# A change to a kernel

A Trainium2 kernel in raw Bass. Each change is traced through the code before it is run; then its result is given, and at the end why.

## The inputs

From the reference program:

~~~python
D_MODEL = 1024
BATCH = 1
SEQ = 1024
DEPTH = 1
HEAD_DIM = 64
HEADS_PER_GROUP = 4
DILATION_GROUPS = ((128, 1), (512, 4), (2048, 16))
N_GROUPS = len(DILATION_GROUPS)
ATTN_WIDTH = N_GROUPS * HEADS_PER_GROUP * HEAD_DIM
ATTN_OUT = HEADS_PER_GROUP * HEAD_DIM
ROPE_THETA = 500000.0
ROPE_DIM = HEAD_DIM // 4
NEG_BIG = -1e30
HYENA_WIDTH = D_MODEL // 2
HYENA_ORDER = 2
HYENA_EMB = 33
HYENA_BANDS = (HYENA_EMB - 1) // 2
HYENA_FILTER_HIDDEN = 64
HYENA_SHORT = 3
HYENA_DECAY_SHORT_PCT = 0.3
HYENA_DECAY_LONG_PCT = 1.5
HYENA_DECAY_TARGET = 1e-2
HYENA_FILTER_INIT = 0.05
PEER_HEADS = 8
PEER_NKEYS = 128
PEER_EXPERTS = PEER_NKEYS * PEER_NKEYS
PEER_KEY_DIM = 128
PEER_TOPK = 16
PEER_CHUNK = 128
N_BRANCH = 2
IN_WIDTH = (HYENA_ORDER + 1) * HYENA_WIDTH + 3 * ATTN_WIDTH + N_BRANCH * D_MODEL
DN_ALPHA = (2.0 * DEPTH) ** 0.25
DN_BETA = (8.0 * DEPTH) ** -0.25
ADA_INIT = 0.2
LN_EPS = 1e-5
kernel_name = 'hybrid_hyena_dilated_attn_peer_encoder'
def setup_inputs(seed: int = 0) -> dict:
    key = jax.random.key(seed)
    ks = jax.random.split(key, 32)
    f32 = jnp.float32
    def nrm(k, shape, scale):
        return jax.random.normal(k, shape, f32) * scale
    L, D, HW, HFH = DEPTH, D_MODEL, HYENA_WIDTH, HYENA_FILTER_HIDDEN
    return {
        'x': nrm(ks[0], (BATCH, SEQ, D), 1.0),
        'c': nrm(ks[1], (BATCH, D), 1.0),
        'positions': jnp.broadcast_to(jnp.arange(SEQ, dtype=jnp.int32)[None, :], (BATCH, SEQ)),
        'w_ada': nrm(ks[2], (L, D, 6 * D), ADA_INIT * D ** -0.5),
        'b_ada': nrm(ks[3], (L, 6 * D), 0.02),
        'w_in': nrm(ks[4], (L, D, IN_WIDTH), D ** -0.5),
        'hy_conv_w': nrm(ks[5], (L, HYENA_SHORT, 3 * HW), HYENA_SHORT ** -0.5),
        'hy_conv_b': nrm(ks[6], (L, 3 * HW), 0.02),
        'hy_f1_w': nrm(ks[7], (L, HYENA_EMB, HFH), HYENA_EMB ** -0.5),
        'hy_f1_b': nrm(ks[8], (L, HFH), 0.1),
        'hy_f1_freq': 1.0 + nrm(ks[9], (L, HFH), 0.01),
        'hy_f2_w': nrm(ks[10], (L, HFH, HFH), HFH ** -0.5),
        'hy_f2_b': nrm(ks[11], (L, HFH), 0.1),
        'hy_f2_freq': 1.0 + nrm(ks[12], (L, HFH), 0.01),
        'hy_f3_w': nrm(ks[13], (L, HFH, 2 * HYENA_ORDER * HW), HYENA_FILTER_INIT * HFH ** -0.5),
        'hy_bias': nrm(ks[14], (L, HYENA_ORDER, HW), 1.0),
        'w_branch_hyena': nrm(ks[15], (L, HW, D), HW ** -0.5),
        'w_branch_attn': nrm(ks[16], (L, ATTN_OUT, D), ATTN_OUT ** -0.5),
        'w_out': nrm(ks[17], (L, D, D), DN_BETA * D ** -0.5),
        'ln1_g': 1.0 + nrm(ks[18], (L, D), 0.01),
        'ln1_b': nrm(ks[19], (L, D), 0.01),
        'peer_wq': nrm(ks[20], (L, D, PEER_HEADS * 2 * PEER_KEY_DIM), D ** -0.5),
        'peer_keys': nrm(ks[21], (L, PEER_HEADS, 2, PEER_NKEYS, PEER_KEY_DIM), PEER_KEY_DIM ** -0.5),
        'peer_u': nrm(ks[22], (L, PEER_EXPERTS, D), D ** -0.5),
        'peer_v': nrm(ks[23], (L, PEER_EXPERTS, D), DN_BETA),
        'ln2_g': 1.0 + nrm(ks[24], (L, D), 0.01),
        'ln2_b': nrm(ks[25], (L, D), 0.01),
    }
def setup_inputs(seed=0):
    import zlib
    import numpy as np
    out = dict(_drawn_inputs(seed))
    spreads = {}
    factors = {'hy_f1_freq': 7.466, 'hy_f2_freq': 7.204, 'ln2_g': 5.715, 'ln2_b': 5.61}
    for name, (base, spread) in spreads.items():
        noise = np.random.default_rng([zlib.crc32(name.encode()), seed]).standard_normal(out[name].shape)
        drawn = base * np.exp(spread * noise) if base else spread * noise
        out[name] = jnp.asarray(drawn.astype(out[name].dtype))
    for name, factor in factors.items():
        out[name] = (out[name] * factor).astype(out[name].dtype)
    return out
~~~

## The kernel

This version passes the check below. Parts that the changes do not touch are left out, as marked.

~~~python
import math
from contextlib import ExitStack
import numpy as np
import concourse.bass as bass
from concourse import mybir
F32 = mybir.dt.float32
F32R = mybir.dt.float32r
F16 = mybir.dt.float16
I32 = mybir.dt.int32
U32 = mybir.dt.uint32
ALU = mybir.AluOpType
ACT = mybir.ActivationFunctionType
AX = mybir.AxisListType.X
P = 128
SEQ = 1024
D = 1024
KT = D // P
# ... lines 18 to 20 left out
HD = 64
SLOTS = 4
ROPE = 8
PH = 8
NK = 128
TOPK = 16
# ... lines 27 to 32 left out
QC = 384
MAGIC = 1.5 * 2.0 ** 23
TWO_PI = (6.28125, 0.0019340515136718750, 1.2556659146443102e-06)
class Chain:
    def __init__(self, eng, sem):
        self.eng, self.sem, self.base, self.n = eng, sem, 0, 0
    def link(self, ins, K=None):
        self.n += 1
        ins.then_inc(self.sem, 1)
        if K is None:
            self.eng.wait_ge(self.sem, self.base + self.n)
        else:
            hold(self.eng, K, self.sem, self.base + self.n)
# ... lines 46 to 48 left out
    def done(self, times):
        assert self.n == self.per, (self.n, self.per)
        self.base, self.n = self.start + times * self.per, 0
def hold(eng, K, sem, value):
    eng.wait_ge(sem, value)
    eng.sem_inc(K["passed"], 1)
# ... lines 55 to 77 left out
        chain.link(v.scalar_tensor_tensor(out=x, in0=turns, scalar=-part, in1=x, op0=ALU.mult, op1=ALU.add))
# ... lines 79 to 83 left out
    ctx = ExitStack()
# ... lines 85 to 184 left out
def stage_spectra(nc, S, K, T):
    ctx = ExitStack()
    with ctx:
# ... lines 188 to 202 left out
        near_ok, far_ok, stored = sem("near_ok"), sem("far_ok"), sem("stored")
# ... lines 204 to 374 left out
def stage_qkv(nc, S, K, T):
    ctx = ExitStack()
    with ctx:
# ... lines 378 to 387 left out
        rows = flat[:, 0:4 * QC].rearrange("p (a b) -> p a b", b=QC)
# ... lines 389 to 395 left out
        stored = [sem(f"stored{k}") for k in range(4)]
# ... lines 397 to 440 left out
        def _(pe):
# ... lines 442 to 445 left out
            def turn(i):
                pe.wait_ge(act_q, i + 1)
                pe.wait_ge(rot, i + 1)
                if i >= 4:
                    hold(pe, K, t_out, i - 3)
                for a in range(3):
                    last = nc.tensor.transpose(tps[:, i % 4, a * P:(a + 1) * P], rows[:, i % 4, a * P:(a + 1) * P], K["ident"][:, :])
                last.then_inc(t_mm, 1)
# ... lines 454 to 606 left out
def stage_mix(nc, S, K, T):
    ctx = ExitStack()
    with ctx:
# ... lines 610 to 624 left out
        weight, both = sb("weight", [P, 32]), sb("both", [P, HD])
# ... lines 626 to 654 left out
        beside, m = [], len(lead)
# ... lines 656 to 733 left out
        def _(pe):
# ... lines 735 to 745 left out
            def scores(n):
                if n:
                    hold(pe, K, s_used, n)
                if n < NEAR:
                    t = n // 2
                    for e in range(2):
                        rows = slice(HD * e, HD * e + HD)
# ... lines 753 to 758 left out
                rows = slice(HD * (hs % 2), HD * (hs % 2) + HD)
# ... lines 760 to 765 left out
            def turn(n):
                hold(pe, K, p_ok, n + 1)
                if n:
                    hold(pe, K, t_act, n)
                    hold(pe, K, t_dve, n)
                if n % SLOTS == 2 and n > NEAR + SLOTS:
                    hold(pe, K, yt_ok, (n - NEAR) // SLOTS)
                for i in range(width(n) // P):
                    last = nc.tensor.transpose(tps[:, i // 2, i % 2 * P:(i % 2 + 1) * P], prob[:, i * P:(i + 1) * P], K["ident"][:, :])
                last.then_inc(t_mm, 1)
# ... lines 776 to 981 left out
def stage_hyena(nc, S, K, T):
    ctx = ExitStack()
    with ctx:
# ... lines 985 to 1056 left out
        def _(pe):
            def turn(o, tt):
                for c in range(4):
                    last = nc.tensor.transpose(turned(tt)[:, c * P:(c + 1) * P],
                                               parity(yh[c])[:, tt // FT, (tt % FT) * P:(tt % FT + 1) * P], K["ident"][:, :])
                last.then_inc(tp, 1)
# ... lines 1063 to 1194 left out
    ctx = ExitStack()
# ... lines 1196 to 1305 left out
    ch.link(v.scalar_tensor_tensor(out=row, in0=row, scalar=stats[:, 12:13], in1=gain, op0=ALU.subtract, op1=ALU.mult))
    return v.scalar_tensor_tensor(out=row, in0=row, scalar=stats[:, 15:16], in1=base, op0=ALU.mult, op1=ALU.add)
def stage_out(nc, S, K, T):
    ctx = ExitStack()
    with ctx:
# ... lines 1311 to 1314 left out
        ln = sb("ln", [P, 2, D])
        x, row = sb("x", [P, 2, D]), sb("row", [P, 2, D])
        stats = sb("stats", [P, 16])
# ... lines 1318 to 1320 left out
        stored = [sem(f"stored{k}") for k in range(2)]
        ln_in, m_hi, m_lo, mm, chain_s = (sem(n) for n in ("ln_in", "m_hi", "m_lo", "mm", "chain"))
        x_used, var_ok, root_ok, row_ok, turned, u_ok = (sem(n) for n in ("x_used", "var_ok", "root_ok", "row_ok", "turned", "u_ok"))
        block = ctx.enter_context(nc.Block())
        rows = lambda t, n: t.rearrange("(a p) n -> a p n", p=P)[n]
# ... lines 1326 to 1341 left out
        def _(pe):
# ... lines 1343 to 1352 left out
            def turn(n):
                s = n % 2
                pe.wait_ge(row_ok, n + 1)
                pe.wait_ge(u_ok, n + 1)
                for k in range(KT):
                    last = nc.tensor.transpose(tps[:, 2 * s + k // 4, (k % 4) * P:(k % 4 + 1) * P],
                                               row[:, s, k * P:(k + 1) * P], K["ident"][:, :])
                last.then_inc(turned, 1)
# ... lines 1361 to 1410 left out
def stage_query(nc, S, K, T):
    ctx = ExitStack()
    with ctx:
# ... lines 1414 to 1427 left out
        stored = [sem(f"stored{k}") for k in range(2)]
        keys_in, u_hi, u_lo, w_hi, w_ok, mm, q_act, q_dve, s_mm, s_act, s_dve, back_mm, back_ok = (sem(n) for n in (
            "keys_in", "u_hi", "u_lo", "w_hi", "w_ok", "mm", "q_act", "q_dve", "s_mm", "s_act", "s_dve", "back_mm", "back_ok"))
        ut, ut_h, ut_l, gelu_a = K["ut"], K["ut_h"], K["ut_l"], K["gelu_a"]
# ... lines 1432 to 1462 left out
        def _(pe):
# ... lines 1464 to 1501 left out
            def ahead(a):
# ... lines 1503 to 1514 left out
        def _(act):
# ... lines 1516 to 1549 left out
            def split(a):
                act.wait_ge(ut_in[a % 2], 16 * (a // 2 + 1))
                nc.scalar.activation(ut_h[a][:, :, :], ut[:, a % 2, :, :], ACT.Copy).then_inc(ut_hi, 1)
# ... lines 1553 to 1565 left out
            act.dma_start(S["ahead"][0], gelu_a[:, 0, :]).then_inc(K["head_stored"][0], 16)
            gelu(1)
            act.wait_ge(gelu_ok, 4)
            act.dma_start(S["ahead"][1], gelu_a[:, 1, :]).then_inc(K["head_stored"][1], 16)
            for s in range(2):
                act.wait_ge(stored[s], 16 * (HP // 2 + 1))
        @block.vector
        def _(dve):
# ... lines 1574 to 1576 left out
            for h in range(2):
                cut = slice(h * HALF, (h + 1) * HALF)
                for k in range(KT):
                    dve.wait_ge(u_hi, KT * h + k + 1)
                    v.tensor_tensor(u_l[:, k, cut], K["u2"][:, k, cut], u_h[:, k, cut].bitcast(F32), ALU.subtract).then_inc(u_lo, 1)
# ... lines 1582 to 1588 left out
            def put(s, n):
                hold(dve, K, s_mm, n + 3)
                dve.wait_ge(stored[s], 16 * (n // 2 + 1))
                v.tensor_copy(sc[:, s, EARLY:KT, :], sps[:, 2 * s + 1, :].rearrange("p (a k) -> p a k", k=NK)).then_inc(s_dve, 1)
# ... lines 1593 to 1617 left out
PICKS = PH * TOPK
AT = 7
HEAD = 2
SPLITS = 3
FIRST = HEAD + AT * KT
BESIDE = NK - FIRST
GATHERED = 2
DENSE = SEQ - GATHERED * P
DT = DENSE // P
DH = DENSE // 2
SLOTS_G = 4
# ... lines 1629 to 1641 left out
def stage_select(nc, S, K, T):
    ctx = ExitStack()
    with ctx:
        sb = lambda n, s, d=F32: ctx.enter_context(nc.sbuf_tensor("se_" + n, s, d))
        sem = lambda n: ctx.enter_context(nc.semaphore("se_" + n))
# ... lines 1647 to 1659 left out
        got = [K["big"][:, r, :] for r in (0, 1, 2, 3, 6, 7)]
# ... lines 1661 to 1664 left out
        gelu_a = K["gelu_a"]
# ... lines 1666 to 1674 left out
        act_stored = [sem(f"act_stored{k}") for k in range(2)]
# ... lines 1676 to 1689 left out
        def _(sp):
# ... lines 1691 to 1700 left out
            sp.dma_start(steps[:, :, :, :].rearrange("p a j x -> p (a j x)"), T["steps"].partition_broadcast(P)).then_inc(small, 16)
            sp.dma_start(K["iota"][:, :], T["iota"][0:NK].partition_broadcast(P)).then_inc(small, 16)
# ... lines 1703 to 1711 left out
        def _(pool):
            def low(n):
                pool.wait_ge(ut_hi, n + 1)
                nc.gpsimd.tensor_tensor(ut_l[split_of(n)][:, :, :], ut[:, n % 2, :, :], ut_h[split_of(n)][:, :, :].bitcast(F32),
                                        ALU.subtract).then_inc(ut_ok, 1)
            def fetch(q):
                if q >= SLOTS_S:
                    pool.wait_ge(dot_ok, q - SLOTS_S + 1)
                nc.gpsimd.indirect_dma_start(got[q % SLOTS_S], None, T["urows"], picked(K, q)).then_inc(got_in[q % SLOTS_S], 16)
# ... lines 1721 to 1751 left out
        def _(act):
            def split(a):
                act.wait_ge(ut_in[a % 2], 16 * (a // 2 + 1))
                if a >= SPLITS:
                    act.wait_ge(a_mm, 2 * (a - SPLITS) + 2)
                nc.scalar.activation(ut_h[split_of(a)][:, :, :], ut[:, a % 2, :, :], ACT.Copy).then_inc(ut_hi, 1)
# ... lines 1758 to 1766 left out
            for a in range(AT * KT):
# ... lines 1768 to 1770 left out
                if a >= 2:
                    act.wait_ge(act_stored[slot], 16 * (a // 2))
# ... lines 1773 to 1779 left out
                act.dma_start(S["ahead"][HEAD + a], gelu_a[:, slot, :]).then_inc(act_stored[slot], 16)
# ... lines 1781 to 1784 left out
            for s in range(2):
                act.wait_ge(act_stored[s], 16 * (AT * KT // 2))
        @block.vector
        def _(dve):
# ... lines 1789 to 1816 left out
            def tokens(n):
# ... lines 1818 to 1847 left out
                v.tensor_tensor(e[:, s, :, :], cv[:, :, :], first, ALU.subtract).then_inc(e_in, 1)
# ... lines 1849 to 1865 left out
                spread = hit[:, :, :, :].rearrange("p a j (k h) -> p (a j) k h", h=PH)
# ... lines 1867 to 1894 left out
def stage_gates(nc, S, K, T):
    ctx = ExitStack()
    with ctx:
        sb = lambda n, s, d=F32: ctx.enter_context(nc.sbuf_tensor("ga_" + n, s, d))
        sem = lambda n: ctx.enter_context(nc.semaphore("ga_" + n))
        G = 4
        TW = 48
# ... lines 1902 to 1908 left out
        more = sb("rows", [P, 2, D])
        got = [more[:, 0, :], more[:, 1, :], flat[:, NK * TW:NK * TW + D], flat[:, NK * TW + D:NK * TW + 2 * D]]
        u_h, u_l = K["u_h"], K["u_l"]
        ut, ut_h, ut_l = K["ut"], K["ut_h"], K["ut_l"]
        gelu_a = K["gelu_a"]
# ... lines 1914 to 1918 left out
        stored = [sem(f"stored{k}") for k in range(2)]
        ut_in = [sem(f"ut_in{k}") for k in range(2)]
        act_stored = [sem(f"act_stored{k}") for k in range(2)]
        got_in = [sem(f"got_in{k}") for k in range(SLOTS_G)]
# ... lines 1923 to 1928 left out
        ROWS = (GATHERED * PICKS - SOON) // TURNS
# ... lines 1930 to 1943 left out
        def _(sp):
            def load(s, n):
                sp.wait_ge(ut_ok, n + 1)
                sp.dma_start(ut[:, s, :, :], T["utab"][n + FIRST]).then_inc(ut_in[s], 16)
            for n in range(1, BESIDE):
                load(n % 2, n)
            sp.wait_ge(stored[0], 16 * PIECES * (BLOCKS // 2))
            for n in range(2):
                sp.dma_start(K["vt"][:, n, :], T["vtab"][n]).then_inc(K["vt_in"][n], 16)
                sp.dma_start(K["c"][:, n, :], S["ahead"][n]).then_inc(K["c_in"][n], 16)
            sp.wait_ge(stored[1], 16 * PIECES * (BLOCKS // 2 - 1))
# ... lines 1955 to 1958 left out
        def _(pool):
            pool.sem_inc(dot_ok, SLOTS_G)
            for q in range(ROWS * TURNS):
                pool.wait_ge(dot_ok, q + 1)
                nc.gpsimd.indirect_dma_start(got[q % SLOTS_G], None, T["urows"],
                                             picked(K, SOON + q)).then_inc(got_in[q % SLOTS_G], 16)
# ... lines 1965 to 1990 left out
        def _(act):
            act.sem_inc(act_out, 4)
            act.sem_inc(gelu_ok, 4)
            for s in range(2):
                act.sem_inc(act_stored[s], 16)
            def split(n):
                act.wait_ge(ut_in[n % 2], 16 * ((n + 1) // 2))
                if n >= SPLITS:
                    act.wait_ge(a_mm, 2 * (n - SPLITS) + 6)
                nc.scalar.activation(ut_h[split_of(n)][:, :, :], ut[:, n % 2, :, :], ACT.Copy).then_inc(ut_hi, 1)
# ... lines 2001 to 2006 left out
            def gelu(a, n, h):
                act.wait_ge(a_mm, 2 * n + h + 5)
                nc.scalar.activation(gelu_a[:, a, h * DH:(h + 1) * DH], aps[:, 2 * a + h, 0:DH], ACT.Gelu).then_inc(gelu_ok, 1)
            def store(block, lo, hi, done):
                act.dma_start(S["gates"].rearrange("i j t -> j i t")[:, lo:hi, block * TW:(block + 1) * TW],
                              wide[block % 2][:, lo:hi, :]).then_inc(done, 16)
# ... lines 2013 to 2024 left out
            for n in range(BESIDE):
                i, q, a = n // TILES, n % TILES, n % 2
                if n + 2 < BESIDE:
                    split(n + 2)
                if n == BESIDE - 1:
                    act.wait_ge(dot_ok, SLOTS_G + ROWS * TURNS)
                    nc.scalar.activation(K["dots"][:, :, :], K["dots"][:, :, :], ACT.Gelu).then_inc(coef_ok, 1)
                act.wait_ge(act_stored[a], 16 * (n // 2 + 1))
                todo = list(groups_beside(q))
# ... lines 2034 to 2037 left out
                for h in range(2):
                    gelu(a, n, h)
                    for b in (todo[:-1], todo[-1:])[h]:
                        m = GROUPS * i + b
                        if m + AHEAD < BLOCKS * BLOCK:
                            weigh(m + AHEAD)
                        if m % BLOCK == 0 and m // BLOCK >= 2:
                            hold(act, K, stored[m // BLOCK % 2], 16 * PIECES * (m // BLOCK // 2))
                        scatter_out(m)
# ... lines 2047 to 2053 stand in the diff
                    store(block, NK // PIECES * c, NK // PIECES * (c + 1), stored[block % 2])
                if BLOCKS * BLOCK - 1 in todo:
                    assert not waiting
                    act.wait_ge(act_out, BLOCKS * BLOCK + 4)
                    for c, (lo, hi) in enumerate(((0, 2), (2, 8), (8, NK))):
                        store(BLOCKS - 1, lo, hi, K["last_gates"][c])
# ... lines 2060 to 2066 stand in the diff
            ch = Chain(dve, chain_s)
            dve.sem_inc(ut_ok, 3)
            w = K["sel"][:, 2, :]
            ch.link(v.tensor_copy(iota[:, :], K["iota"][:, :]))
            ch.link(v.tensor_scalar(gs[:, 1, :], w, GATE_SCALE, None, ALU.mult))
            ch.link(v.tensor_copy(gh16[:, :], gs[:, 1, :]))
            ch.link(v.tensor_copy(gs[:, 0, :], gh16[:, :]))
            ch.link(v.tensor_tensor(gs[:, 1, :], gs[:, 1, :], gs[:, 0, :], ALU.subtract))
            v.sem_inc(shares_ok, 1)
            def one_hot(m, b):
                dve.wait_ge(mm, m + 1)
                for t in range(G):
                    at = slice(m * G + t, m * G + t + 1)
                    v.tensor_scalar(second[:, b, t, :], iota[:, :], K["sel"][:, 1, at], None, ALU.is_equal)
                    if t in BY_ACT:
                        last = v.tensor_scalar(first[:, b, 0, t, :], iota[:, :], K["sel"][:, 0, at], None, ALU.is_equal)
                        continue
# ... lines 2084 to 2087 left out
            def dot(i, j):
                k, turn = j % SLOTS_G, ROWS // SLOTS_G * i + j // SLOTS_G
                dve.wait_ge(got_in[k], 16 * (turn + 1))
# ... lines 2091 to 2094 left out
            def low(n):
                dve.wait_ge(ut_hi, n)
                v.tensor_tensor(ut_l[split_of(n)][:, :, :], ut[:, n % 2, :, :], ut_h[split_of(n)][:, :, :].bitcast(F32),
                                ALU.subtract).then_inc(ut_ok, 1)
# ... lines 2099 to 2113 left out
def stage_values(nc, S, K, T, out):
    ctx = ExitStack()
    with ctx:
        sb = lambda n, s, d=F32: ctx.enter_context(nc.sbuf_tensor("va_" + n, s, d))
        sem = lambda n: ctx.enter_context(nc.semaphore("va_" + n))
        sums = K["sums"]
        GT = 4
        NG = NK // GT
        BODY = NG - 2
        vt, wt, c = K["vt"], K["wt"], K["c"]
        vt_h, vt_l = sb("vt_h", [P, 2, GT, D], F32R), sb("vt_l", [P, 2, GT, D], F32R)
        c_h, c_l = sb("c_h", [P, 2, GT, DENSE], F32R), sb("c_l", [P, 2, GT, DENSE], F32R)
        got = sb("rows", [P, SLOTS_G, D])
# ... lines 2127 to 2133 stand in the diff
        vt_hi, vt_ok, c_ok, c_hi, c_lo, f_mm, f_ok = (sem(n) for n in ("vt_hi", "vt_ok", "c_ok", "c_hi", "c_lo", "f_mm", "f_ok"))
        group_mm, done_mm, done_ok = (sem(n) for n in ("group_mm", "done_mm", "done_ok"))
        ln_in, x1_used, var_ok, root_ok, row_ok, stored, chain_s = (sem(n) for n in (
            "ln_in", "x1_used", "var_ok", "root_ok", "row_ok", "stored", "chain"))
        stay_ok, added_ok, gain_ok, scaled_ok, last_ok = (sem(n) for n in (
            "stay_ok", "added_ok", "gain_ok", "scaled_ok", "last_ok"))
        row_used = sem("row_used")
        got_in = [sem(f"got_in{k}") for k in range(SLOTS_G)]
        block = ctx.enter_context(nc.Block())
        rows = lambda t, n: t.rearrange("(a p) n -> a p n", p=P)[n]
# ... lines 2144 to 2151 stand in the diff
            pair = tt if tt < STAY else STAY
            return fps[:, 2 * pair:2 * pair + 2, :]
        @block.sync
        def _(sp):
            def load(s, n):
                sp.wait_ge(c_lo, n + 1)
                sp.dma_start(c[:, s, :], S["ahead"][bass.ds(n, 1)][0]).then_inc(c_in[s], 16)
                sp.dma_start(wt[:, s, :], S["gates"][bass.ds(n, 1)][0]).then_inc(wt_in[s], 16)
                sp.wait_ge(vt_ok, n + 1)
                sp.dma_start(vt[:, s, :], T["vtab"][bass.ds(n, 1)][0]).then_inc(vt_in[s], 16)
            sp.wait_ge(K["last_gates"][1], 16)
            for n in range(2, 8):
                load(n % 2, n)
            sp.wait_ge(K["last_gates"][2], 16)
# ... lines 2166 to 2180 stand in the diff
                if n >= 2:
                    by_act = sum(STAYS[:n - 1])
                    if by_act:
                        pool.wait_ge(stay_ok, by_act)
                    if n - 1 - by_act:
                        pool.wait_ge(x1_used, n - 1 - by_act)
                pool.dma_start(x1[:, n % 2, :], rows(S["x1"], order[n])).then_inc(x1_in[n % 2], 16)
            pool.sem_inc(row_used, SLOTS_G)
            pool.wait_ge(c_lo, 4)
# ... lines 2190 to 2200 stand in the diff
        @block.tensor
        def _(pe):
            pe.sem_inc(group_mm, 2)
            def part(s, t, tt, h, first, last, into=None):
                return product3(nc, banks(tt if into is None else into)[:, h, :],
                                (c_h[:, s, t, tt * P:(tt + 1) * P], c_l[:, s, t, tt * P:(tt + 1) * P]),
                                (vt_h[:, s, t, half(h)], vt_l[:, s, t, half(h)]), first, last)
            def passing(s, g, j):
                pe.wait_ge(f_ok, STAY * g + j + 1)
                for h in range(2):
                    for t in range(GT):
                        last = part(s, t, STAY + j, h, t == 0, t == GT - 1)
                return last.then_inc(f_mm, 1)
            def staying(s, tt, last_group):
                for h in range(2):
                    for t in range(GT):
                        last = part(s, t, tt, h, False, last_group and t == GT - 1)
                return last
            def ready(g):
                pe.wait_ge(vt_ok, GT * g + GT + 2)
                pe.wait_ge(c_lo, GT * g + GT + 2)
            def group(s, g):
                ready(g)
                for j in range(STAY):
                    passing(s, g, j)
                    last = staying(s, j, False)
                last.then_inc(group_mm, 1)
            pe.wait_ge(f_ok, 1)
            for t in range(GT):
                pe.wait_ge(vt_ok, t + 3)
                pe.wait_ge(c_lo, t + 3)
                for tt in [STAY] + list(range(STAY - 1)):
                    for h in range(2):
                        last = part(0, t, tt, h, t == 0, tt == STAY and t == GT - 1)
                    if tt == STAY and t == GT - 1:
                        last.then_inc(f_mm, 1)
            for h in range(2):
                passing(0, 0, h + 1)
                for t in range(GT):
                    last = part(0, t, STAY - 1, h, t == 0, False)
            last.then_inc(group_mm, 1)
            group(1, 1)
            with pe.Fori(1, BODY // 2) as i:
                for s in range(2):
                    group(s, 2 * i + s)
            ready(BODY)
            pe.wait_ge(f_ok, STAY * BODY + 1)
            for h in range(2):
                for t in range(GT):
                    part(0, t, STAY, h, t == 0, False)
# ... lines 2251 to 2270 stand in the diff
                act.wait_ge(group_mm, g + 1)
                act.wait_ge(vt_in[t % 2], GT // 2 * 16 * g + 16 * (t // 2 + 1))
                nc.scalar.activation(vt_h[:, s, t, :], vt[:, t % 2, :], ACT.Copy).then_inc(vt_hi, 1)
            def split_coef(s, g, t):
                act.wait_ge(group_mm, g + 1)
                act.wait_ge(c_ok, GT * g + t + 1)
                nc.scalar.activation(c_h[:, s, t, :], c[:, t % 2, :], ACT.Copy).then_inc(c_hi, 1)
            def split(s, g, t):
                split_value(s, g, t)
                split_coef(s, g, t)
            def stay(k):
                act.wait_ge(x1_in[k % 2], 16 * (k // 2 + 1))
                nc.scalar.activation(sums[:, order[k], :], x1[:, k % 2, :], ACT.Copy, scale=ALPHA).then_inc(stay_ok, 1)
            for t in range(GT):
                split_coef(0, 0, t)
                split_value(0, 0, t)
            for t in range(GT):
                split(1, 1, t)
            with act.Fori(1, NG // 2 - 1) as i:
# ... lines 2290 to 2310 stand in the diff
        def _(dve):
            v = nc.vector
            ch = Chain(dve, chain_s)
            dve.sem_inc(c_ok, 2)
            dve.sem_inc(c_lo, 2)
            dve.sem_inc(vt_ok, 2)
            dve.sem_inc(f_ok, 1)
            def coefficients(g, t):
                r = t % 2
                count = GT // 2 * 16 * g + 16 * (t // 2 + 1)
                dve.wait_ge(c_in[r], count)
                dve.wait_ge(wt_in[r], count)
                v.tensor_tensor(c[:, r, :], c[:, r, :], wt[:, r, :], ALU.mult).then_inc(c_ok, 1)
            def coef_low(s, g, t):
                dve.wait_ge(c_hi, GT * g + t + 1)
                v.tensor_tensor(c_l[:, s, t, :], c[:, t % 2, :], c_h[:, s, t, :].bitcast(F32), ALU.subtract).then_inc(c_lo, 1)
            def value_low(s, g, t):
                dve.wait_ge(vt_hi, GT * g + t + 1)
                v.tensor_tensor(vt_l[:, s, t, :], vt[:, t % 2, :], vt_h[:, s, t, :].bitcast(F32), ALU.subtract).then_inc(vt_ok, 1)
            def wide_banks(tt):
                return banks(tt).rearrange("p a b -> p (a b)")
            def add_sums(g, j):
                hold(dve, K, f_mm, STAY * g + j + 1)
                row = sums[:, GATHERED + STAY + j, :]
                v.tensor_tensor(row, row, wide_banks(STAY), ALU.add).then_inc(f_ok, 1)
            def first_sums(j):
                dve.wait_ge(f_mm, j + 1)
                v.tensor_copy(sums[:, GATHERED + STAY + j, :], wide_banks(STAY)).then_inc(f_ok, 1)
            def take_row(q):
                k, n = q % SLOTS_G, q % GATHERED
                dve.wait_ge(got_in[k], 16 * (q // SLOTS_G + 1))
                share = coef[:, n, q // GATHERED:q // GATHERED + 1]
                if q < GATHERED:
                    v.tensor_scalar(sums[:, n, :], got[:, k, :], share, None, ALU.mult).then_inc(row_used, 1)
                    return
                hold(dve, K, row_used, q - GATHERED + 1 + SLOTS_G)
                v.scalar_tensor_tensor(out=sums[:, n, :], in0=got[:, k, :], scalar=share, in1=sums[:, n, :],
# ... lines 2348 to 2370 stand in the diff
                    coefficients(0, t)
                coef_low(0, 0, t)
# ... lines 2373 to 2378 stand in the diff
            gate2 = K["ada_row"][:, 2:4, :].rearrange("p a b -> p (a b)")
            def residual(k):
                r, tt = sums[:, order[k], :], order[k] - GATHERED
                if 0 <= tt < STAY:
                    return
                if tt >= STAY:
                    dve.wait_ge(f_ok, 1 + STAY * (BODY - 1) + tt - STAY + 1)
                ch.link(v.tensor_tensor(r, r, gate2, ALU.mult))
# ... lines 2387 to 2427 stand in the diff
        S[name] = nc.dram_tensor("scratch_" + name, shape, dt, kind="Internal").ap()
    dram("spec", (2, KT, P, 2, HW))
    dram("cm", (CM_TILES, P, SEQ))
    dram("v", (SEQ, QKV // 3))
    dram("near", (SEQ, NEAR_ROW))
    dram("ya", (P, 2, SEQ))
    dram("x1", (SEQ, D))
    dram("scores", (KT - EARLY, P, 2 * PH, NK))
    dram("gates", (NK, NK, DENSE))
    dram("ahead", (NK, P, DENSE))
    ctx = ExitStack()
    with ctx:
        K = {}
        def keep(name, shape, dt=F32):
            K[name] = ctx.enter_context(nc.sbuf_tensor("k_" + name, shape, dt))
# ... lines 2443 to 2448 stand in the diff
        keep("sin", [P, KT, ROPE])
        keep("ada_col", [P, 4 * KT])
        keep("ada_row", [P, 4, HALF])
        keep("silu", [P, KT])
        early = ExitStack()
        with early:
# ... lines 2455 to 2463 left out
            K["wada"] = early.enter_context(nc.sbuf_tensor("k_wada", [P, ADA_BUFS, 2 * D], F32))
# ... lines 2465 to 2468 left out
        with (nc.sbuf_tensor("k_u1_h", [P, KT, SEQ], F32R) as u_h, nc.sbuf_tensor("k_u1_l", [P, KT, SEQ], F32R) as u_l,
              nc.sbuf_tensor("k_qk", [P, HEADS - KT, SEQ], F32) as qk):
# ... lines 2471 to 2477 left out
        with nc.sbuf_tensor("k_wo_h", [P, KT, D], F32R) as wo_h, nc.sbuf_tensor("k_wo_l", [P, KT, D], F32R) as wo_l:
# ... lines 2479 to 2485 left out
        with nc.sbuf_tensor("k_u_h", [P, KT, SEQ], F32R) as u_h, nc.sbuf_tensor("k_u_l", [P, KT, SEQ], F32R) as u_l:
            K["u_h"], K["u_l"] = u_h, u_l
            with nc.sbuf_tensor("k_u_row", [P, GATHERED, D], F32) as u_row, nc.sbuf_tensor("k_sel", [P, 3, DENSE], F32) as sel, \
                    nc.sbuf_tensor("k_iota", [P, NK], F32) as iota:
                K["u_row"], K["iota"] = u_row, iota
                K["sel"] = sel
                with nc.sbuf_tensor("k_ut", [P, 2, KT, P], F32) as ut, \
                        nc.sbuf_tensor("k_ut_h", [P, 2, KT, P], F32R) as ut_h, \
                        nc.sbuf_tensor("k_ut_l", [P, 2, KT, P], F32R) as ut_l, \
                        nc.sbuf_tensor("k_gelu_a", [P, 2, DENSE], F32) as gelu_a:
# ... lines 2496 to 2498 left out
                    with nc.sbuf_tensor("k_kv", [P, EARLY, 2 * PH, TOPK], F32) as kv, \
                            nc.sbuf_tensor("k_ki", [P, EARLY, 2 * PH, TOPK], U32) as ki:
# ... lines 2501 to 2504 left out
                    for n in ("c_in", "wt_in", "vt_in"):
                        K[n] = [late.enter_context(nc.semaphore(f"{n}{k}")) for k in range(2)]
# ... lines 2507 to 2513 left out
def layouts(x, c, positions, w_ada, b_ada, w_in, hy_conv_w, hy_conv_b, hy_f1_w, hy_f1_b, hy_f1_freq,
# ... lines 2515 to 2535 left out
    def table_cols(a):
        both = np.stack([np.cos(a), np.sin(a)]).astype(f)
        return both.reshape(2, KT, P, a.shape[1] // P, P).transpose(3, 2, 0, 1, 4)
    def table_rows(a):
        both = np.stack([np.cos(a), np.sin(a)]).astype(f)
# ... lines 2541 to 2560 left out
    half, own = np.arange(2)[None, :, None], np.arange(P)[None, None, :]
# ... lines 2562 to 2604 left out
    arrays, T = {}, {}
# ... lines 2606 to 2608 left out
        T[name] = nc.dram_tensor("in_" + name, a.shape, mybir.dt.from_np(a.dtype), kind="ExternalInput").ap()
# ... lines 2610 to 2612 left out
~~~

## The check

Each version is built for the chip and then run in the instruction-level simulator with its race detector on. The run must end, and the outputs must be finite and agree with the reference within bounds. A version can fail by a data race, a semaphore race, a deadlock, NaN or inf, wrong values, a read of memory that it has not written, or a refusal by the build. The simulator fills memory that was never written with NaN and refuses most reads of bytes that still belong to an earlier tile.

## Change 1, to the kernel above

~~~diff
--- before.py
+++ after.py
@@ -2047,7 +2047,8 @@
                         if m % BLOCK == BLOCK - 1 and m // BLOCK < BLOCKS - 1:
                             waiting += [(m // BLOCK, c, m) for c in range(PIECES)]
                 act.wait_ge(gelu_ok, 2 * n + 6)
-                act.dma_start(S["ahead"][n + FIRST], gelu_a[:, a, :]).then_inc(act_stored[a], 16)
+                done = act_stored[a] if n < BESIDE - 1 else K["last_ahead"]
+                act.dma_start(S["ahead"][n + FIRST], gelu_a[:, a, :]).then_inc(done, 16)
                 if waiting:
                     block, c, m = waiting.pop(0)
                     act.wait_ge(act_out, m + 5)
@@ -2060,7 +2061,7 @@
             act.wait_ge(stored[0], 16 * PIECES * (BLOCKS // 2))
             act.wait_ge(stored[1], 16 * PIECES * (BLOCKS // 2 - 1))
             for s in range(2):
-                act.wait_ge(act_stored[s], 16 * (BESIDE // 2 + 1))
+                act.wait_ge(act_stored[s], 16 * (BESIDE // 2 + 1 - s))
         @block.vector
         def _(dve):
             v = nc.vector
@@ -2127,7 +2128,7 @@
         coef = K["dots"]
         x1, mix = sb("x1", [P, 2, D]), K["edge"][:, 2 * D + 4 * DENSE:3 * D + 4 * DENSE]
         stats = sb("stats", [P, KT, 16])
-        ln = vt
+        ln = got[:, 0:2, :]
         fps = ctx.enter_context(nc.psum_tensor("va_fps", [P, 8, HALF], F32))
         pair = lambda n: [sem(f"{n}{k}") for k in range(2)]
         c_in, wt_in, vt_in, x1_in = K["c_in"], K["wt_in"], K["vt_in"], pair("x1_in")
@@ -2144,8 +2145,8 @@
         half = lambda h: slice(h * HALF, (h + 1) * HALF)
         vrows = T["vtab"].rearrange("i j d -> (i j) d")
         STAY = DT // 2
-        FINAL = [STAY, 0, STAY + 1, 1, STAY + 2, 2]
-        order = [GATHERED + tt for tt in FINAL] + list(range(GATHERED))
+        FINAL = [STAY, 0, 1, STAY + 1, 2, STAY + 2]
+        order = list(range(GATHERED)) + [GATHERED + tt for tt in FINAL]
         STAYS = [GATHERED <= t < GATHERED + STAY for t in order]
         last_order = list(range(GATHERED)) + [GATHERED + tt for tt in FINAL]
         def banks(tt):
@@ -2166,15 +2167,16 @@
             with sp.Fori(4, NK // 2 - 1) as i:
                 for s in range(2):
                     load(s, 2 * i + s)
+            sp.wait_ge(K["last_ahead"], 16)
             for n in range(2):
                 load(n, NK - 2 + n)
-            for n in range(KT):
-                if n < KT - 1:
-                    sp.wait_ge(row_ok, n + 1)
-                else:
-                    sp.wait_ge(last_ok, 1)
+            for n in range(KT - 1):
+                sp.wait_ge(row_ok, n + 1)
                 sp.dma_start(rows(out[0], last_order[n]), sums[:, last_order[n], :]).then_inc(stored, 16)
-            sp.wait_ge(stored, 16 * KT)
+            for h in range(2):
+                sp.wait_ge(last_ok, h + 1)
+                sp.dma_start(rows(out[0], last_order[KT - 1])[:, half(h)], sums[:, last_order[KT - 1], half(h)]).then_inc(stored, 16)
+            sp.wait_ge(stored, 16 * (KT + 1))
         @block.gpsimd
         def _(pool):
             def load_x1(n):
@@ -2190,11 +2192,15 @@
             for q in range(GATHERED * PICKS):
                 pool.wait_ge(row_used, q + 1)
                 nc.gpsimd.indirect_dma_start(got[:, q % SLOTS_G, :], None, vrows, picked(K, q)).then_inc(got_in[q % SLOTS_G], 16)
-            for n in range(KT):
+            for n in range(2):
+                load_x1(n)
+            pool.wait_ge(row_used, GATHERED * PICKS + SLOTS_G)
+            pool.dma_start(ln, T["ln"][2:4, :].partition_broadcast(P)).then_inc(ln_in, 16)
+            for n in range(2, KT):
                 load_x1(n)
             for n in range(KT - 1):
                 pool.wait_ge(scaled_ok, n + 1)
-                if n + 1 >= GATHERED:
+                if GATHERED <= n + 1 < KT - 1:
                     pool.wait_ge(added_ok, n + 2 - GATHERED)
                 row = sums[:, last_order[n], :]
                 nc.gpsimd.tensor_tensor(row, row, ln[:, 1, :], ALU.add).then_inc(row_ok, 1)
@@ -2251,20 +2257,22 @@
             for tt in range(STAY):
                 staying(0, tt, False)
             ready(BODY + 1)
-            def both(tt, into):
+            def both(tt, into, by_half=None):
                 for h in range(2):
                     for s in range(2):
                         for t in range(GT):
                             last = part(s, t, tt, h, s == 0 and t == 0, s == 1 and t == GT - 1, into)
+                    if h == 0 and by_half is not None:
+                        last.then_inc(by_half, 1)
                 return last
             staying(1, STAY, True).then_inc(done_mm, 1)
             staying(1, 0, True).then_inc(done_mm, 1)
+            staying(1, 1, True).then_inc(done_mm, 1)
             pe.wait_ge(done_ok, 1)
             both(STAY + 1, STAY).then_inc(done_mm, 1)
-            staying(1, 1, True).then_inc(done_mm, 1)
+            staying(1, 2, True).then_inc(done_mm, 1)
             pe.wait_ge(done_ok, 2)
-            both(STAY + 2, 0).then_inc(done_mm, 1)
-            staying(1, 2, True).then_inc(done_mm, 1)
+            both(STAY + 2, 0, done_mm).then_inc(done_mm, 1)
         @block.scalar
         def _(act):
             def split_value(s, g, t):
@@ -2290,21 +2298,26 @@
                 for s in range(2):
                     for t in range(GT):
                         split(s, 2 * i + s, t)
-            for t in range(GT):
-                split(0, NG - 2, t)
-            for t in range(GT):
-                split(1, NG - 1, t)
-                if t < STAY:
-                    stay(2 * t + 1)
-            act.wait_ge(vt_ok, NK + 2)
-            act.dma_start(ln[:, :, :], T["ln"][2:4, :].partition_broadcast(P)).then_inc(ln_in, 16)
+            def root(n):
+                act.wait_ge(var_ok, n + 1)
+                nc.scalar.activation(stats[:, n, 14:15], stats[:, n, 13:14], ACT.Sqrt).then_inc(root_ok, 1)
             def scale_row(n):
                 act.wait_ge(gain_ok, n + 1)
                 row = sums[:, last_order[n], :]
                 nc.scalar.activation(row, row, ACT.Copy, scale=stats[:, n, 15:16]).then_inc(scaled_ok, 1)
-            for n in range(KT):
-                act.wait_ge(var_ok, n + 1)
-                nc.scalar.activation(stats[:, n, 14:15], stats[:, n, 13:14], ACT.Sqrt).then_inc(root_ok, 1)
+            for t in range(GT):
+                split(0, NG - 2, t)
+                if t == GT - 2:
+                    for n in range(GATHERED):
+                        root(n)
+            for t in range(GT):
+                split(1, NG - 1, t)
+                if t < STAY:
+                    stay([k for k in range(KT) if STAYS[k]][t])
+                if t < GATHERED:
+                    scale_row(t)
+            for n in range(GATHERED, KT):
+                root(n)
                 if n < KT - 1:
                     scale_row(n)
         @block.vector
@@ -2348,23 +2361,29 @@
                                        op0=ALU.mult, op1=ALU.add).then_inc(row_used, 1)
             def rows_of(g):
                 return EDGE_ROWS.get(g, 9)
-            def turn(s, g, add):
+            def turn(s, g, add, beside=None):
                 start, count = sum(rows_of(b) for b in range(g)), rows_of(g)
                 def take_rows(place):
                     for j in range(count * place // (GT + 1), count * (place + 1) // (GT + 1)):
                         take_row(start + j)
                 for t in range(GT):
                     coefficients(g + 1, t)
+                    if g == 0 and t == 0:
+                        add(0)
                     take_rows(t)
+                    if beside:
+                        beside(t)
                     coef_low(1 - s, g + 1, t)
                     value_low(1 - s, g + 1, t)
-                    if t == 0:
+                    if g and t == 0:
                         add(0)
                     if t == 2:
                         add(1)
                 take_rows(GT)
+                if beside:
+                    beside(GT)
                 add(2)
-            EDGE_ROWS = {0: 4, 1: 8, BODY - 2: 6, BODY - 1: 4}
+            EDGE_ROWS = {0: 4, 1: 8, 2: 10, BODY - 1: 0}
             assert sum(rows_of(g) for g in range(BODY)) == GATHERED * PICKS
             for t in range(GT):
                 if t >= 2:
@@ -2373,6 +2392,7 @@
                 value_low(0, 0, t)
             for k in range(3):
                 dve.wait_ge(K["last_gates"][k], 16)
+            dve.wait_ge(K["last_ahead"], 16)
             turn(0, 0, first_sums)
             for g in range(1, BODY - 2):
                 turn(g % 2, g, lambda j: add_sums(g, j))
@@ -2387,41 +2407,72 @@
                 dve.wait_ge(x1_in[k % 2], 16 * (k // 2 + 1))
                 ch.link(v.scalar_tensor_tensor(out=r, in0=x1[:, k % 2, :], scalar=ALPHA, in1=r, op0=ALU.mult, op1=ALU.add))
                 v.sem_inc(x1_used, 1)
-            turn(0, BODY - 2, lambda j: add_sums(BODY - 2, j))
-            turn(1, BODY - 1, lambda j: add_sums(BODY - 1, j))
-            for t in range(GT):
-                coefficients(NG - 1, t)
-                residual(t)
-                coef_low(1, NG - 1, t)
-                value_low(1, NG - 1, t)
-            hold(dve, K, row_used, GATHERED * PICKS + SLOTS_G)
-            for k in range(GT, KT):
-                residual(k)
-            dve.wait_ge(ln_in, 16)
-            dve.wait_ge(stay_ok, STAY)
-            for n in range(KT):
-                tt = last_order[n] - GATHERED
-                r = sums[:, last_order[n], :]
-                if tt >= 0:
-                    hold(dve, K, done_mm, n - GATHERED + 1)
-                    ch.link(v.tensor_tensor(mix[:, :], wide_banks(0 if n == KT - 2 else tt), gate2, ALU.mult))
-                    v.sem_inc(done_ok, 1)
-                    ch.link(v.tensor_tensor(r, r, mix[:, :], ALU.add))
-                    v.sem_inc(added_ok, 1)
-                st = stats[:, n, :]
+            def measure(n):
+                st, r = stats[:, n, :], sums[:, last_order[n], :]
                 for h in range(2):
                     last = v.bn_stats(st[:, 6 * h:6 * h + 6], r[:, half(h)])
                 ch.link(last)
+                spread(n)
+            def spread(n):
+                st = stats[:, n, :]
                 ch.link(v.bn_aggr(st[:, 12:14], st[:, 0:12]))
                 v.tensor_scalar(st[:, 13:14], st[:, 13:14], EPS, None, ALU.add).then_inc(var_ok, 1)
+            def centre(n, h=slice(0, D)):
+                st, r = stats[:, n, :], sums[:, last_order[n], h]
+                return v.scalar_tensor_tensor(out=r, in0=r, scalar=st[:, 12:13], in1=ln[:, 0, h], op0=ALU.subtract, op1=ALU.mult)
+            def centred(n):
+                st = stats[:, n, :]
                 dve.wait_ge(root_ok, n + 1)
                 v.reciprocal(st[:, 15:16], st[:, 14:15])
-                centred = v.scalar_tensor_tensor(out=r, in0=r, scalar=st[:, 12:13], in1=ln[:, 0, :], op0=ALU.subtract, op1=ALU.mult)
-                if n < KT - 1:
-                    centred.then_inc(gain_ok, 1)
-                    continue
-                ch.link(centred)
-                v.scalar_tensor_tensor(out=r, in0=r, scalar=st[:, 15:16], in1=ln[:, 1, :], op0=ALU.mult, op1=ALU.add).then_inc(last_ok, 1)
+                centre(n).then_inc(gain_ok, 1)
+            def gathered_rows(t):
+                if t < 2:
+                    residual(t)
+                elif t == 2:
+                    for n in range(GATHERED):
+                        measure(n)
+                else:
+                    if t == 3:
+                        dve.wait_ge(ln_in, 16)
+                    centred(t - 3)
+            turn(0, BODY - 2, lambda j: add_sums(BODY - 2, j))
+            hold(dve, K, row_used, GATHERED * PICKS + SLOTS_G)
+            turn(1, BODY - 1, lambda j: add_sums(BODY - 1, j), gathered_rows)
+            for t in range(GT):
+                coefficients(NG - 1, t)
+                residual(GATHERED + t)
+                coef_low(1, NG - 1, t)
+                value_low(1, NG - 1, t)
+            for k in range(GATHERED + GT, KT):
+                residual(k)
+            dve.wait_ge(stay_ok, STAY)
+            for n in range(GATHERED, KT - 1):
+                tt = last_order[n] - GATHERED
+                r = sums[:, last_order[n], :]
+                hold(dve, K, done_mm, n - GATHERED + 1)
+                ch.link(v.tensor_tensor(mix[:, :], wide_banks(tt), gate2, ALU.mult))
+                v.sem_inc(done_ok, 1)
+                ch.link(v.tensor_tensor(r, r, mix[:, :], ALU.add))
+                v.sem_inc(added_ok, 1)
+                measure(n)
+                centred(n)
+            n = KT - 1
+            st = stats[:, n, :]
+            for h in range(2):
+                r = sums[:, last_order[n], half(h)]
+                hold(dve, K, done_mm, n - GATHERED + h + 1)
+                ch.link(v.tensor_tensor(mix[:, half(h)], wide_banks(0)[:, half(h)], gate2[:, half(h)], ALU.mult))
+                ch.link(v.tensor_tensor(r, r, mix[:, half(h)], ALU.add))
+                last = v.bn_stats(st[:, 6 * h:6 * h + 6], r)
+            ch.link(last)
+            spread(n)
+            dve.wait_ge(root_ok, n + 1)
+            ch.link(v.reciprocal(st[:, 15:16], st[:, 14:15]))
+            for h in range(2):
+                r = sums[:, last_order[n], half(h)]
+                ch.link(centre(n, half(h)))
+                v.scalar_tensor_tensor(out=r, in0=r, scalar=st[:, 15:16], in1=ln[:, 1, half(h)],
+                                       op0=ALU.mult, op1=ALU.add).then_inc(last_ok, 1)
 def build(nc, T, out, stages=None):
     S = {}
     def dram(name, shape, dt=F32):
@@ -2443,6 +2494,7 @@
         K["v_in"] = [ctx.enter_context(nc.semaphore(f"v_in{k}")) for k in range(4)]
         K["passed"] = ctx.enter_context(nc.semaphore("passed"))
         K["head_stored"] = [ctx.enter_context(nc.semaphore(f"head_stored{k}")) for k in range(HEAD)]
+        K["last_ahead"] = ctx.enter_context(nc.semaphore("last_ahead"))
         K["last_gates"] = [ctx.enter_context(nc.semaphore(f"last_gates{k}")) for k in range(3)]
         keep("ident", [P, P])
         keep("cos", [P, KT, ROPE])
~~~

### Trace

1. Hunks, in order.
- Gates loop: the `S["ahead"][n + FIRST]` store of the last trip signals `K["last_ahead"]` instead of `act_stored[1]`.
- Gates end: the final `act_stored[s]` wait becomes `16 * (BESIDE // 2 + 1 - s)`.
- `ln` moves from `vt` to `got[:, 0:2, :]`.
- `FINAL` and `order` are permuted; `STAYS` and `last_order` follow.
- SP: a wait on `last_ahead`; the last row is stored in two halves.
- Pool: x1 loads 0 and 1, then a `row_used` wait, the `ln` DMA and the other x1 loads; the `added_ok` condition changes.
- PE: the tail is reordered, and `both` gets `by_half`.
- ACT: `root` is split out; `root`, `stay` and `scale_row` sit among the splits; its `ln` DMA goes.
- DVE `turn`: a `beside` hook, an earlier `add(0)` for g = 0, and new `EDGE_ROWS`.
- DVE: a `last_ahead` wait and a rewritten tail.
- `build`: one new semaphore.

2. Gates counts. FIRST = 2 + 56 = 58 and BESIDE = 70. Slot 0 stores at n = 0, 2, ..., 68, which is 35 stores; with the initial 16 that makes 16*36, and the end waits for 16*36. Slot 1 stores at n = 1, ..., 67, which is 34, making 16*35; the end waits for 16*35. Trip 69 waits for 16*35 before refilling slot 1, also met. No count is short.

3. Does anything touch the in-flight last store too early? It writes row 127 of `S["ahead"]`, read by `load(1, 127)` after `sp.wait_ge(K["last_ahead"], 16)`. The Fori reads rows 8 to 125. Its first load also waits `c_lo` >= 9; the value is 6 before `turn(0, 0, ...)`, so that load already follows the DVE wait on `last_ahead`.

4. Its source, `gelu_a[:, 1, :]`, is released after the gates. If the visible tensors stack from `k_u_h`, the sizes are 32 + 32 + 8 + 9 + 0.5 + 24 KiB, then `gelu_a` at 105.5 to 111.5, slot 1 from 108.5. Stacked from the same base, `vt_h`, `vt_l`, `c_h`, `c_l` end at 32, 64, 88 and 112, and `got` starts at 112. Slot 1 then falls in `c_l[:, 1, 2:4, :]`, first written by `coef_low(1, 1, 2)` inside `turn(0, 0, ...)`, after `dve.wait_ge(K["last_ahead"], 16)`. The earlier `coef_low(0, 0, t)` covers 88 to 100. The lines that place the remaining tensors are left out, so this closes only on the printed sizes.

5. Row counts: groups 0, 1, 2 and 29 take 4 + 8 + 10 + 0 = 22, and 26 groups take 9 = 234; together 256 = 2*128. All takes end in group 28. For g = 0, `add(0)` waits `f_mm` >= 1; PE needs `vt_ok` and `c_lo` at 6 for that, and 2 + 4 of each precede the turn. No cycle.

6. `ln` in `got`: Pool waits `row_used` >= 260 = 4 + 256, and every `take_row` increments on its reading instruction, after its `got_in` wait. So the gather writes and their reads end before the `ln` DMA. DVE waits `ln_in` before `centred(0)`; Pool's add reads `ln` after `scaled_ok`, which follows ACT's `gain_ok` wait and hence DVE's `ln_in` wait. Ordered.

7. Orders: FINAL = [3, 0, 1, 4, 2, 5], so `order` = `last_order` = [0, 1, 5, 2, 3, 6, 4, 7], with staying positions 3, 4 and 6. For x1 slots, load 2 needs `x1_used` 1; load 3 needs 2; load 4 needs 3; load 5 needs `stay_ok` 1 and `x1_used` 3; load 6 needs 2 and 3; load 7 needs 2 and 4. Each covers the consumer two positions earlier.

8. Can the mixed tail deadlock? Turn 29, t = 0: `residual(0)` needs x1 load 0, which Pool issues after its last gather and before its 260 wait. `coef_low(0, 30, 0)` needs `group_mm` 31, after group 28. `add(0)` needs `f_mm` 88; PE's pass needs `f_ok` 88 = 1 + 87, present. At t = 2, DVE issues `measure(0)` and `measure(1)` before `coef_low(0, 30, 2)`; ACT does `split(0, 30, 2)` and only then waits `var_ok` 1 and 2. That split needs `c_ok` 123, given by `coefficients(30, 2)`. At t = 3, `centred(0)` needs `root_ok` 1, issued before `split(0, 30, 3)`. `centred(1)` and `add(2)` follow; `add(1)` at t = 2 has raised `f_ok` to 90 for PE's third pass.

9. Group 31 then runs. `split(1, 31, t)` needs `group_mm` 32, given by group 29 with no later ACT help. `residual(2)` raises `x1_used` to 3 and frees load 4. ACT: split 0, `stay(3)` on load 3, `scale_row(0)`; split 1, `stay(4)` on load 4, `scale_row(1)`; split 2, `stay(6)` on load 6. Load 5 needs `stay_ok` 1 and load 6 needs 2, both given. `residual(5)` uses load 5 and frees load 7, used by `residual(7)`. The `f_ok` waits are 89, 90 and 91; the total is 1 + 3 + 87 = 91. It terminates.

10. PSUM tail. `done_mm` runs: tile 3 -> 1, tile 0 -> 2, tile 1 -> 3, tile 4 -> 4, tile 2 -> 5, tile 5 halves -> 6 and 7. DVE holds 1 to 5 for n = 2 to 6, in tile order 3, 0, 1, 4, 2, then 6 and 7. Tile 4 overwrites banks 6 and 7 after `done_ok` 1, which follows the linked read of tile 3. Tile 5 overwrites banks 0 and 1 after `done_ok` 2, following the read of tile 0. Is reading half 0 during half 1 a collision? The Trainium skill says different banks do not collide; half 0 is bank 0 and half 1 is bank 1, and matmuls complete in order, so `by_half` covers the whole first half.

11. DVE dependencies. The Trainium skill warns that its drain does not make a same-engine read-after-write safe. `residual`, the adds, the second `bn_stats` and `bn_aggr` are linked. In `centred`, the unlinked reciprocal writes column 15, while `centre` reads column 12; ACT reads column 15 after the later `centre` completes. For n = 7 the reciprocal is linked before use, and each `centre` half is linked before its final multiply. The first half's `bn_stats` has linked instructions after it before `bn_aggr`.

12. Outputs: `var_ok`, `root_ok`, `gain_ok` and `scaled_ok` go in n order on both sides. Pool waits `added_ok` 1 to 5 for its n = 1 to 5; n = 2 to 6 on DVE supply 5. `last_ok` 1 and 2 release disjoint halves. Stores number 7 + 2 = 9, matching `16 * (KT + 1)`. New operands on DVE are SBUF slices or a PSUM slice read by Vector, at most one from PSUM.

13. No fault follows from the printed lines. The riskiest access is the early-released `gelu_a` slot under the later write of `c_l`, closed by `dve.wait_ge(K["last_ahead"], 16)` subject to the unseen placement; next is the half-by-half tile 5, closed by `done_mm` 6 and 7. The forecast is a pass.

Verdict before the run: it passes the check (chance of passing: 87 in 100).

### Result

The version passed the check. It also gave the right result on a Trainium2 chip.

## Why change 1 passed

A near version deadlocked:

~~~text
DeadlockException: Deadlock detected!
simulate(): machine quiescent with 6 timeline(s) still parked — deadlock:
  The program has branches, so an instruction said to be still to come may never run.
  Core 0: PL is stuck at I-30023 (TensorTensor, kernel.py:2206): va_added_ok (Sem210) is 5 and must be >= 6. Everything found on this core that adds to it has run; DVE I-33503 (EventSemaphore, just before kernel.py:2413) is the last in program order.
  Core 0: SP is stuck at I-28951 (DMACopy, kernel.py:2175): va_row_ok (Sem206) is 6 and must be >= 7. PL I-30023 (TensorTensor, kernel.py:2206) would add 1, but PL is stuck at it.
[cut]
~~~

From that version to this one (the hunks that bear on the fault; 6 others are left out):

~~~diff
--- before.py
+++ after.py
@@ -2201,5 +2201,5 @@
             for n in range(KT - 1):
                 pool.wait_ge(scaled_ok, n + 1)
-                if n + 1 >= GATHERED:
+                if GATHERED <= n + 1 < KT - 1:
                     pool.wait_ge(added_ok, n + 2 - GATHERED)
                 row = sums[:, last_order[n], :]
~~~

The place most easily broken is the Pool's final add loop. The change splits the last row (n = 7) out of DVE's main loop. `for n in range(GATHERED, KT - 1)` therefore runs n = 2 to 6 and executes `v.sem_inc(added_ok, 1)` five times, where the kernel before the change, looping over all rows with `tt >= 0`, did so six times.

The Pool loop `for n in range(KT - 1)` asks for `added_ok` of n + 2 - GATHERED, which is n. With `if n + 1 >= GATHERED:` the trip n = 6 asks for 6, which nothing supplies. The near version's message says exactly that: `va_added_ok` is 5 and must be >= 6, and everything that adds to it has run. SP then waits for `va_row_ok` 7, which the stuck Pool add would give.

`if GATHERED <= n + 1 < KT - 1:` restricts the waits to n = 1 to 5, values 1 to 5. Dropping the wait at n = 6 leaves no data unordered: the Pool still waits `scaled_ok` 7, which follows ACT's `gain_ok` 7 and so DVE's add and `centre(6)`.

The rule, from the code and the message: the value a wait asks for must not exceed the sum of all the increments its semaphore will get.

The trace in hindsight. The forecast was right. Step 12 decided it: "Pool waits `added_ok` 1 to 5" against five DVE increments, the count the near version got wrong. Step 13 nevertheless called the early-released `gelu_a` slot riskiest. Recounting gives 256 gathered rows, `f_ok` 91, `done_mm` 7 and nine stores. Step 4 rested on left-out placement lines and said so. The pass settles, for the simulator, that placement doubt and the deadlock questions of steps 8 and 9; the right result on the chip agrees.

To carry over. When the last trip is split out of a loop that increments a semaphore, recount the increments left and compare them with the largest value every other engine waits for. Where a wait is dropped, name the other wait that still orders the data.
